# A change to a kernel

A Trainium2 kernel in Tile for eight cores. Each change is traced through the code before it is run; then its result is given, and at the end why.

## The inputs

From the reference program:

~~~python
D_MODEL = 1024
BATCH = 1
SEQ = 256
DEPTH = 2
GRID_W = 64
CTX_LEN = 256
N_MIXERS = 2
RET_HEADS = 4
RET_QK_DIM = D_MODEL // RET_HEADS
RET_V_DIM = 2 * D_MODEL // RET_HEADS
RET_CHUNK = 128
NAT_HEAD_DIM = 32
NAT_HEADS = D_MODEL // NAT_HEAD_DIM
NAT_WIN_ROWS = 8
NAT_WIN_COLS = 16
MLP_HIDDEN = 4 * D_MODEL
ROPE_BASE = 10000.0
LN_EPS = 1e-5
DN_ALPHA = (2.0 * DEPTH) ** 0.25
DN_BETA = (8.0 * DEPTH) ** -0.25
N_RET_LAYERS = (DEPTH + 1) // 2
N_NAT_LAYERS = DEPTH // 2
kernel_name = 'hybrid_retention_natten_dit'
_drawn_inputs = setup_float32
def setup_float32(seed: int = 0) -> dict:
    key = jax.random.key(0)
    ks = jax.random.split(key, 17)
    f32 = jnp.float32
    def nrm(k, shape, scale):
        return jax.random.normal(k, shape, f32) * scale
    qk_w = RET_HEADS * RET_QK_DIM
    v_w = RET_HEADS * RET_V_DIM
    base_decay = jnp.log(-jnp.log(1.0 - 2.0 ** (-5.0 - jnp.arange(RET_HEADS, dtype=f32))))
    return {
        'x': nrm(ks[0], (BATCH, SEQ, D_MODEL), 1.0),
        'c': nrm(ks[1], (BATCH, D_MODEL), 1.0),
        'ctx': nrm(ks[2], (BATCH, CTX_LEN, D_MODEL), 1.0),
        'c_ctx': nrm(ks[3], (D_MODEL,), 1.0),
        'ada_w': nrm(ks[4], (DEPTH, D_MODEL, 6 * D_MODEL), 0.5 * D_MODEL ** -0.5),
        'ada_b': nrm(ks[5], (DEPTH, 6 * D_MODEL), 0.02),
        'ret_w_in': nrm(ks[6], (N_RET_LAYERS, D_MODEL, 2 * qk_w + 2 * v_w), D_MODEL ** -0.5),
        'ret_w_o': nrm(ks[7], (N_RET_LAYERS, v_w, D_MODEL), DN_BETA * v_w ** -0.5),
        'ret_decay': base_decay + nrm(ks[8], (N_RET_LAYERS, 2, RET_HEADS), 0.1),
        'nat_w_in': nrm(ks[9], (N_NAT_LAYERS, D_MODEL, 3 * D_MODEL), D_MODEL ** -0.5),
        'nat_w_o': nrm(ks[10], (N_NAT_LAYERS, D_MODEL, D_MODEL), DN_BETA * D_MODEL ** -0.5),
        'nat_rpb': nrm(ks[11], (N_NAT_LAYERS, NAT_HEADS, 2 * NAT_WIN_ROWS - 1, 2 * NAT_WIN_COLS - 1), 0.1),
        'mlp_w1': nrm(ks[12], (DEPTH, D_MODEL, MLP_HIDDEN), D_MODEL ** -0.5),
        'mlp_w2': nrm(ks[13], (DEPTH, MLP_HIDDEN, D_MODEL), DN_BETA * MLP_HIDDEN ** -0.5),
        'ln_g': 1.0 + nrm(ks[14], (DEPTH, 2, D_MODEL), 0.02),
        'ln_b': nrm(ks[15], (DEPTH, 2, D_MODEL), 0.02),
    }
def setup_float32(seed=0):
    import zlib
    import numpy as np
    out = dict(_drawn_inputs(seed))
    spreads = {}
    factors = {'ada_b': 3.274, 'nat_rpb': 64.0}
    for name, (base, spread) in spreads.items():
        noise = np.random.default_rng([zlib.crc32(name.encode()), seed]).standard_normal(out[name].shape)
        drawn = base * np.exp(spread * noise) if base else spread * noise
        out[name] = jnp.asarray(drawn.astype(out[name].dtype))
    for name, factor in factors.items():
        out[name] = (out[name] * factor).astype(out[name].dtype)
    return out
def setup_inputs():
    return {k: jnp.asarray(v).astype(jnp.bfloat16) for k, v in setup_float32(0).items()}
~~~

## The kernel

This version passes the check below. Parts that the changes do not touch are left out, as marked.

~~~python
import numpy as np
import ml_dtypes
from concourse import mybir, bass
from concourse.libnrt import PhysicalAddress
BF = mybir.dt.bfloat16
F32 = mybir.dt.float32
ALU = mybir.AluOpType
ACT = mybir.ActivationFunctionType
AX = mybir.AxisListType
GROUPS = [list(range(8))]
ALPHA = (2.0 * 2) ** 0.25
EPS = 1e-5
# ... lines 13 to 47 left out
    same = (p[:, None] // 64 == p[None, :] // 64) & (p[:, None] % 16 == p[None, :] % 16)
# ... lines 49 to 60 left out
    same = (j2[:, None] == j2[None, :]) & (t2[:, None] == t2[None, :])
# ... lines 62 to 71 left out
def kernel(tc, ins, outs):
# ... lines 73 to 84 left out
    with contextlib.ExitStack() as es:
        cst = es.enter_context(tc.sbuf_pool(name="cst", bufs=1))
# ... lines 87 to 92 left out
        def bank(shape, dt=F32, nm="bank"):
            return psp.tile(shape, dt, name=nm, tag="bank")
# ... lines 95 to 97 left out
        V, S_, P_, T_ = nc.vector, nc.scalar, nc.gpsimd, nc.tensor
        wz = cst.tile([128, 512], BF, name="wz")
# ... lines 100 to 104 left out
        epsc = cst.tile([128, 1], F32, name="epsc")
        V.memset(epsc[:], EPS)
        pad = cst.tile([64, 128], BF, name="pad")
        V.memset(pad[:], 0.0)
        class Block:
# ... lines 110 to 124 left out
            def send(self, src, out=None, **kw):
                dst, sem = self.dsts[self.n], self.cc.sems[self.n]
                self.n += 1
                i = self.cc.remote_dma_broadcast_einops(dst[:] if out is None else out(dst), src, remote_sem=sem, **kw)
# ... lines 129 to 144 left out
        mf1 = cst.tile([128, 2, 8, 6], F32, name="mf1")
        og = act.tile([128, 8, 256], BF, name="og")
        kvp = act.tile([128, 1536], BF, name="kvp")
        mf0 = [cst.tile([128, 2, 8, nb], F32, name=f"mf0{nb}") for nb in (2, 4)]
        dsts = [mf0[0], kvp, mf0[1]]
        rct = {}
        for nm in ("c0", "hc0", "c1", "hc1", "m00", "m01", "mf", "he0", "m10", "m11", "he1", "n0", "n1", "hn", "f0", "f1"):
# ... lines 152 to 155 left out
            else:
                rct[nm] = rc_tile(nm, "rc" + nm)
                dsts += [rct[nm][:, 0:512], rct[nm][:, 512:1028]] if nm in ("c0", "m11", "n0", "n1", "f0", "f1") else [rct[nm]]
        xb = Block(0, *dsts, og[0:64], og[64:128])
        xb.p2p()
        cvec = cst.tile([128, 2, 8], BF, name="cvec")
        S_.dma_start(out=cvec[:, 0], in_=ins["c"][0].rearrange("(p k) -> p k", p=128))
        S_.dma_start(out=cvec[:, 1], in_=ins["c_ctx"][:].rearrange("(p k) -> p k", p=128))
# ... lines 164 to 167 left out
        ab0a = cst.tile([128, 2], BF, name="ab0a")
        S_.dma_start(out=ab0a[:], in_=ins["ada_b"][0][bass.ds(pid_a * 256, 256)].rearrange("(b p) -> p b", p=128))
        cid = cst.tile([128, 128], BF, name="cid")
        S_.dma_start(out=cid[:], in_=bfc[:, 0:128])
        ident = cid[:]
        cb = cst.tile([128, 1187], BF, name="cb")
        fl = cst.tile([128, 576], F32, name="fl")
# ... lines 175 to 184 left out
        th = cst.tile([128, 2, 8], F32, name="th")
        S_.activation(th[:], cvec[:], ACT.Exp, scale=-1.0)
        V.tensor_scalar(out=th[:], in0=th[:], scalar1=1.0, scalar2=None, op0=ALU.add)
        V.reciprocal(th[:], th[:])
        scv = cst.tile([128, 8, 2], BF, name="scv")
        V.tensor_tensor(out=scv[:].rearrange("p k v -> p v k"), in0=th[:], in1=cvec[:], op=ALU.mult)
        fc = cst.tile([128, 708], F32, name="fc")
        diff, hm, blk, aid = fc[:, 0:128], fc[:, 128:132], fc[:, 132:260], fc[:, 260:388]
        dec = cst.tile([128, 2], BF, name="dec")
        S_.dma_start(out=dec[:], in_=ins["ret_decay"][0].rearrange("a b -> b a").broadcast_to([128, 2]))
# ... lines 195 to 200 left out
        def ada_send(ps, ab, nb, nm):
            mine = cst.tile([128, 2, nb], F32, name=f"mm{nm}")
# ... lines 203 to 206 left out
        ps = ada_mm(aw0a, 2)
        mod0, ev0 = ada_send(ps, ab0a[:], 2, "0a")
        kv = act.tile([128, 1536], BF, name="kv", tag="kv")
        ij = cst.tile([64, 12, 2, 4, 16], BF, name="ij")
        for j in range(2):
            P_.tensor_copy(ij[:, :, j], ident[0:64, 0:48].rearrange("p (g c) -> p g c", c=4).unsqueeze(3).broadcast_to([64, 12, 4, 16]))
# ... lines 213 to 216 left out
        rope = cst.tile([128, 257], F32, name="rope")
# ... lines 218 to 225 left out
        ab0b = cst.tile([128, 4], BF, name="ab0b")
        xT = act.tile([128, 2, 8, 128], BF, name="xT", tag="t4a")
        hT0 = act.tile([128, 2, 8, 128], BF, name="hT0", tag="t4b")
        for s in range(2):
# ... lines 230 to 234 left out
            else:
                S_.copy(xT[:, s], pt[:])
            warm(2)
        nc.sync.dma_start(out=aw0b[:], in_=adw[0][:, :, bass.ds(pid * 512 + 2048, 512)])
        S_.dma_start(out=ab0b[:], in_=ins["ada_b"][0][bass.ds(pid_a * 512 + 2048, 512)].rearrange("(b p) -> p b", p=128))
        warm(4)
        op1 = cst.tile([128, 2, 8], F32, name="op1")
        V.tensor_scalar(out=op1[:], in0=mod0[:, :, 8:16], scalar1=1.0, scalar2=None, op0=ALU.add)
        for s in range(2):
            for k in range(8):
                if k not in (1, 4, 7):
                    V.tensor_scalar(out=hT0[:, s, k], in0=xT[:, s, k], scalar1=op1[:, s, k:k + 1], scalar2=mod0[:, s, k:k + 1], op0=ALU.mult, op1=ALU.add)
                else:
                    S_.activation(hT0[:, s, k], xT[:, s, k], ACT.Identity, scale=op1[:, s, k:k + 1], bias=mod0[:, s, k:k + 1])
        lam = cst.tile([128, 2], F32, name="lam")
        S_.activation(lam[:], dec[:], ACT.Exp)
        P_.tensor_scalar(out=lam[:], in0=lam[:], scalar1=-1.0, scalar2=None, op0=ALU.mult)
        lf, lb = lam[:, 0:1], lam[:, 1:2]
        sm = cst.tile([128, 12], F32, name="sm")
        P_.tensor_tensor(out=sm[:, 0:1], in0=lf, in1=J, op=ALU.mult)
        P_.tensor_scalar(out=sm[:, 1:2], in0=J, scalar1=-1.0, scalar2=1.0, op0=ALU.mult, op1=ALU.add)
        P_.tensor_tensor(out=sm[:, 1:2], in0=sm[:, 1:2], in1=lb, op=ALU.mult)
        P_.tensor_tensor(out=sm[:, 2:3], in0=sm[:, 0:1], in1=sm[:, 1:2], op=ALU.subtract)
        P_.tensor_tensor(out=sm[:, 3:4], in0=sm[:, 0:1], in1=sm[:, 1:2], op=ALU.add)
        P_.tensor_scalar(out=sm[:, 3:4], in0=sm[:, 3:4], scalar1=128.0, scalar2=None, op0=ALU.mult)
        P_.tensor_scalar(out=sm[:, 4:6], in0=lam[:], scalar1=256.0, scalar2=None, op0=ALU.mult)
        P_.tensor_scalar(out=sm[:, 6:7], in0=J, scalar1=256.0, scalar2=128.0, op0=ALU.mult, op1=ALU.add)
        P_.tensor_scalar(out=sm[:, 7:8], in0=J, scalar1=-256.0, scalar2=384.0, op0=ALU.mult, op1=ALU.add)
        P_.tensor_tensor(out=sm[:, 6:8], in0=sm[:, 6:8], in1=lam[:], op=ALU.mult)
        P_.tensor_scalar(out=sm[:, 8:9], in0=lb, scalar1=-1.0, scalar2=None, op0=ALU.mult)
        nlb = sm[:, 8:9]
        msk = act.tile([128, 2, 2, 128], F32, name="msk", tag="msk")
# ... lines 267 to 269 left out
        P_.tensor_scalar(out=dpos, in0=diff, scalar1=0.0, scalar2=None, op0=ALU.max)
        P_.tensor_scalar(out=dneg, in0=diff, scalar1=0.0, scalar2=None, op0=ALU.min)
        def masks_act():
            S_.activation(e[0], dpos, ACT.Exp, scale=lf)
            S_.activation(e[1], dneg, ACT.Exp, scale=nlb)
            S_.activation(e[2], diff, ACT.Exp, scale=lf, bias=sm[:, 4:5])
            S_.activation(e[3], diff, ACT.Exp, scale=nlb, bias=sm[:, 5:6])
            S_.activation(e[4], diff, ACT.Exp, scale=lf, bias=sm[:, 6:7])
            S_.activation(e[5], diff, ACT.Exp, scale=nlb, bias=sm[:, 7:8])
            S_.activation(msk[:, 1, 0], diff, ACT.Exp, scale=sm[:, 2:3], bias=sm[:, 3:4])
        def masks_pool():
            P_.affine_select(out=e[0], in_=e[0], pattern=[[1, 128]], compare_op=ALU.is_ge, fill=0.0, base=0, channel_multiplier=-1)
            P_.affine_select(out=e[1], in_=e[1], pattern=[[-1, 128]], compare_op=ALU.is_ge, fill=0.0, base=0, channel_multiplier=1)
            P_.tensor_tensor(out=msk[:, 0, 0], in0=e[0], in1=e[1], op=ALU.add)
            P_.tensor_tensor(out=msk[:, 0, 1], in0=e[2], in1=e[3], op=ALU.add)
            P_.tensor_tensor(out=msk[:, 1, 1], in0=e[4], in1=e[5], op=ALU.add)
# ... lines 286 to 290 left out
        def proj(s, w, n=512, mid=None):
            ps = bank([128, n], nm="ps_proj")
            for k in range(8):
                if mid is not None and k in mid:
                    mid[k]()
# ... lines 296 to 314 left out
        psk = proj(0, wqk[:, :, 1], 256)
        ps = proj(1, wqk[:, :, 1], 256)
        S_.activation(qkb[:, 1, 1], ps[:], ACT.Copy)
        psq = proj(0, wqk[:, :, 0], 256)
        ps = proj(1, wqk[:, :, 0], 256)
        S_.copy(qkb[:, 1, 0], ps[:])
        rope_lat(psk, 1)
        rope_lat(psq, 0)
        ps = proj(0, wv[:])
        S_.copy(vv[:, 0], ps[:])
# ... lines 325 to 327 left out
        ps = proj(1, wv[:])
# ... lines 329 to 334 left out
        def silu_gate(ps):
            tg = tmp.tile([128, 512], F32, name="tg")
            S_.activation(tg[:], ps[:], ACT.Exp, scale=-1.0)
            S_.activation(tg[:], tg[:], ACT.Ln, bias=1.0)
            S_.activation(tg[:], tg[:], ACT.Exp, scale=-1.0)
# ... lines 340 to 356 left out
        lng = cst.tile([128, 4, 256], BF, name="lng")
        lnb = cst.tile([128, 4, 256], BF, name="lnb")
        def load_ln(n):
            for j in range(2):
                for t_, nm in ((lng, "ln_g"), (lnb, "ln_b")):
                    v = ins[nm].rearrange("a b (c f) -> c (a b) f", c=4)
                    src = v[:, n].unsqueeze(1).broadcast_to([4, 16, 256]) if n < 3 else v[:, n].unsqueeze(0).broadcast_to([16, 4, 256])
                    P_.dma_start(out=t_[64 * j:64 * j + 64, n], in_=src)
# ... lines 365 to 367 left out
        def load_w1(l, dep=None):
            w = wts.tile([128, 8, 512], BF, name=f"w1_{l}", tag=("w10", "wqk")[l])
            d = nc.sync.dma_start(out=w[:], in_=ins["mlp_w1"][l].rearrange("(k p) n -> p k n", p=128))
            if dep is not None:
                after(d, dep)
            w1.append(w)
        def load_w2(l, dep=None):
            w = wts.tile([128, 4, 1024], BF, name=f"w2_{l}", tag=("w20", "wv")[l])
            d = nc.sync.dma_start(out=w[:], in_=ins["mlp_w2"][l].rearrange("(e p) n -> p e n", p=128))
            if dep is not None:
# ... lines 378 to 383 left out
        def mod_rows(l, parts, gates):
            mb = cst.tile([128, 64], BF, name=f"modbf{l}")
# ... lines 386 to 390 left out
        def mod_rows2(l, mb):
            pt = bank([64, 128], BF, nm="ps_modT")
            T_.transpose(pt[:], mb[:], ident)
            rows = cst.tile([64, 128], BF, name=f"modrows{l}")
            V.tensor_copy(rows[:], pt[:])
            return rows
        def row_pair(rows, x):
            ps = bank([128, 2, 2, 128], nm="ps_rows")
            for n in range(2):
                for u in range(2):
                    T_.matmul(ps[:, n, u], lhsT=ij[:, 2 * (x + n) + u].rearrange("p j c t -> p (j c t)"), rhs=rows[:], start=True, stop=True)
            return ps[:].rearrange("p n u f -> p n (u f)")
# ... lines 403 to 410 left out
        def gate_cp(pss, nm, tag=None):
            t_ = cst.tile([128, 1024], BF, name=nm, tag=tag or nm)
            for n in range(2):
                S_.copy(t_[:, 512 * n:512 * n + 512], pss[n][:].rearrange("p i f -> p (i f)"))
# ... lines 415 to 427 left out
        def sel_r(j):
            return fc[:, 388:516] if j is None else fc[:, 516 + 64 - 64 * j:516 + 192 - 64 * j]
        def rstd_chain(out, var):
            S_.activation(out, var, ACT.Ln, bias=epsc[:])
            S_.activation(out, out, ACT.Exp, scale=-0.5)
        S = act.tile([128, 2, 3, 128], BF, name="S", tag="S")
        def scores(o, kt):
# ... lines 435 to 439 left out
            V.scalar_tensor_tensor(out=S[:, o, 0:2], in0=ps[:, 0:2], scalar=1.0 / 16.0, in1=msk[:, o], op0=ALU.mult, op1=ALU.mult)
            V.scalar_tensor_tensor(out=S[:, o, 2], in0=ps[:, 2], scalar=1.0 / 16.0, in1=msk[:, o, 0], op0=ALU.mult, op1=ALU.mult)
# ... lines 442 to 445 left out
        class LN:
# ... lines 447 to 453 left out
            def pre(self):
                nm = self.nm
                self.axs = act.tile([128, 2], F32, name=f"axs{nm}")
                P_.memset(self.axs[:, 1:2], 0.0)
                j_ = tmp.tile([128, 256], BF, name="axj")
                V.tensor_scalar(out=j_[:], in0=self.ax, scalar1=ALPHA, scalar2=0.0, op0=ALU.mult, op1=ALU.add, accum_out=self.axs[:, 0:1])
            def begin(self):
                self.ps = bank([128, 256], nm="ps_red")
                if self.sums:
                    self.pm = bank([128, 3], nm="ps_st")
                    T_.matmul(self.pm[:, 0:2], lhsT=blk, rhs=self.axs[:], start=True, stop=False)
                if self.bf:
                    T_.matmul(self.ps[:], lhsT=cb[:, 736:864], rhs=self.ax, start=True, stop=False)
                    T_.matmul(self.ps[:], lhsT=cb[:, 864:992], rhs=self.ax, start=False, stop=False)
                else:
                    T_.matmul(self.ps[:], lhsT=aid, rhs=self.ax, start=True, stop=False)
# ... lines 470 to 483 left out
            def s2(self):
# ... lines 485 to 495 left out
            def n1(self, A):
                self.t_ = tmp.tile([128, 256], F32, name="lnt")
                V.scalar_tensor_tensor(out=self.t_[:], in0=self.ps[:], scalar=self.tot[:, 0:1], in1=A, op0=ALU.subtract, op1=ALU.mult)
            def n2(self, B):
                self.hb = act.tile([128, 256], BF, name=f"hb{self.nm}", tag=f"hb{self.ti}")
                for u in range(2):
                    f = slice(128 * u, 128 * u + 128)
                    V.scalar_tensor_tensor(out=self.hb[:, f], in0=self.t_[:, f], scalar=self.tot[:, 3:4], in1=B[:, f], op0=ALU.mult, op1=ALU.add)
            def resid(self, li):
                nm = self.nm
                z = act.tile([128, 256], F32, name=f"z{nm}", tag=f"z{self.ti}")
                V.tensor_scalar(out=z[:], in0=self.ps[:], scalar1=self.tot[:, 0:1], scalar2=self.tot[:, 3:4], op0=ALU.subtract, op1=ALU.mult)
                P_.tensor_tensor(out=z[:], in0=z[:], in1=lng[:, li], op=ALU.mult)
                P_.tensor_tensor(out=z[:], in0=z[:], in1=lnb[:, li], op=ALU.add)
                return z[:]
            def tr(self):
                self.pt = [bank([128, 128], BF, nm="ps_hT") for u in range(2)]
                for u in range(2):
                    T_.transpose(self.pt[u][:], self.hb[:, 128 * u:128 * u + 128], ident)
# ... lines 515 to 535 left out
        def on_tr(s):
# ... lines 537 to 540 left out
            S_.copy(o_[:], pt[:])
            onT.append(o_)
        def ab(nm, pair, li, mid=None):
            a_ = cst.tile([128, 256], F32, name=f"A{nm}", tag=f"A{nm[-1]}")
            b_ = cst.tile([128, 256], F32, name=f"B{nm}", tag=f"B{nm[-1]}")
            V.scalar_tensor_tensor(out=a_[:], in0=pair[:, 1], scalar=1.0, in1=lng[:, li], op0=ALU.add, op1=ALU.mult)
            if mid is not None:
                mid()
# ... lines 549 to 572 left out
        lc[0].pre()
# ... lines 574 to 578 left out
        def y_mm(s, n, mid=None):
            ps = bank([128, 512], nm="ps_y")
            for e4 in range(4):
                if mid is not None and e4 == 2:
                    mid()
# ... lines 584 to 596 left out
        ab1 = cst.tile([128, 6], BF, name="ab1")
# ... lines 598 to 602 left out
        rp0 = row_pair(rows0, 0)
        lc[0].begin()
        gt2 = [gate_row(rows0, 40, "g2_0")]
        lc[0].add(rcs[0], sel_c, sel_r(None), True)
        AB0 = [ab("00", rp0, 0, lc[0].s1)]
        on_tr(1)
        gmm = gate_mm(rows0, 56)
        lc[0].s2()
        gt2.append(gate_cp(gmm, "g2_1"))
        rp1 = row_pair(rows0, 2)
        lc[0].s3()
        gmm = gate_mm(rows0, 48)
        lc[0].n1(AB0[0][0][:])
        lc[0].n2(AB0[0][1][:])
        gt1.append(gate_cp(gmm, "g1_1"))
        psy0 = y_mm(1, 0, lc[0].tr)
        hT1[0] = lc[0].send(xb)
        load_ln(3)
        psy1 = y_mm(1, 1)
        y_ev(1, 0, psy0)
        evy1 = y_ev(1, 1, psy1)
        rcs.append(xb.a2a(ys[1], False))
        load_w2(0, evy1)
        load_aw1(6, 8)
        nwin = ins["nat_w_in"][0].rearrange("(k p) n -> p k n", p=128)
        nw = wts.tile([128, 3, 8, 128], BF, name="nw", tag="wg")
        nwo = wts.tile([128, 1024], BF, name="nwo", tag="wo")
        def load_nw(i, dep=None):
            d = nc.sync.dma_start(out=nw[:, i], in_=nwin[:, :, bass.ds(pid * 128 + 1024 * i, 128)])
            if dep is not None:
                after(d, dep)
        load_nw(1)
        ax1[0] = lc[0].resid(0)
        AB0.append(ab("01", rp1, 0))
        lc[1].begin()
        def rhs_k(hT, kk):
            return hT[kk // 4][:, :, :, kk % 4, :].rearrange("p r j t -> p j r t")
        def fblk(kk):
            return 2 * (kk % 4) + kk // 4
        def mlp1(l, hT, uT, m, mid=None):
            ps = bank([128, 2, 8, 16], nm="ps_u")
            for kk in range(8):
                if mid is not None and kk == 4:
                    mid()
                T_.matmul(ps[:], lhsT=w1[l][:, fblk(kk), 128 * m:128 * m + 128], rhs=rhs_k(hT, kk), start=(kk == 0), stop=(kk == 7))
            return square_relu(ps, uT, m)
        def square_relu(ps, uT, m):
            p_ = ps[:].rearrange("p j r t -> p (j r t)")
            ru = tmp.tile([128, 256], F32, name="ru")
            S_.activation(ru[:], p_, ACT.Relu)
            return V.tensor_tensor(out=uT[:, m].rearrange("p j r t -> p (j r t)"), in0=ru[:], in1=ru[:], op=ALU.mult)
        def mlp1_halves(l, hT, uT, mids):
            ps = [bank([128, 2, 8, 16], nm="ps_u") for m in range(4)]
            for u in range(2):
                for m in range(4):
                    if (u, m) in mids:
                        mids[u, m]()
                    for kk in range(4 * u, 4 * u + 4):
                        T_.matmul(ps[m][:], lhsT=w1[l][:, fblk(kk), 128 * m:128 * m + 128], rhs=rhs_k(hT, kk), start=(kk == 0), stop=(kk == 7))
                    if u == 1:
                        square_relu(ps[m], uT, m)
        def mlp2_mm(l, uT, j, mid=None):
            ps = [bank([128, 512], nm="ps_y2") for n in range(2)]
            for n, ms in ((0, (0, 1, 2)), (1, (0, 1, 2)), (0, (3,)), (1, (3,))) if j == 0 else ((0, (0, 1, 2, 3)), (1, (0, 1, 2, 3))):
                if mid is not None and ms == (3,) and n == 0:
                    mid()
                for m in ms:
                    T_.matmul(ps[n][:], lhsT=uT[:, m, j].rearrange("p r t -> p (r t)"), rhs=w2[l][:, m, 512 * n:512 * n + 512], start=(m == 0), stop=(m == 3))
            return ps
        def mlp2_ev(ps, ys, j, gt, sums=True, halves=False):
            for n in range(2):
                if not sums:
                    ev = V.tensor_tensor(out=ys[:, j, 512 * n:512 * n + 512], in0=ps[n][:], in1=gt[:, 512 * n:512 * n + 512], op=ALU.mult)
                    continue
                ev = V.scalar_tensor_tensor(out=ys[:, j, 512 * n:512 * n + 512], in0=ps[n][:], scalar=1.0, in1=gt[:, 512 * n:512 * n + 512], op0=ALU.mult, op1=ALU.mult, accum_out=row_sum(ys[:, j], n))
                if halves:
                    xb.half(ys[:, j], n)
            return ev
        def mlp2(l, uT, ys, j, gt, sums=True, halves=False):
            return mlp2_ev(mlp2_mm(l, uT, j), ys, j, gt, sums, halves)
        def new_u(nm):
            return act.tile([128, 4, 2, 8, 16], BF, name=f"uT{nm}", tag=f"uT{int(nm) % 2}")
        def new_ys(nm, tag):
            return act.tile([128, 2, 1028], BF, name=f"ysm{nm}", tag=tag)
        uT = [new_u("0"), new_u("1")]
        ysm = [new_ys("m00", "t4b"), new_ys("m01", "t4a")]
        def lc1a():
            lc[1].add(rcs[1], sel_c, sel_r(None), True)
            lc[1].s1()
        def lc1():
            lc[1].s2()
            lc[1].s3()
            lc[1].n1(AB0[1][0][:])
            lc[1].n2(AB0[1][1][:])
        mlp1_halves(0, hT1[0], uT[0], {(1, 1): lc1a})
        lc1()
        rcm = [[None] * 2, [None] * 2]
        ps0 = mlp2_mm(0, uT[0], 0)
        lc[1].tr()
        hT1[1] = lc[1].send(xb)
        mlp2_ev(ps0, ysm[0], 0, gt2[0], False)
        rcm[0][0] = xb.a2a(ysm[0][:, 0], False)
        ev01 = mlp2(0, uT[0], ysm[0], 1, gt2[0], False)
        rcm[0][1] = xb.a2a(ysm[0][:, 1], False)
        ax1[1] = lc[1].resid(0)
        pada = ada_mm(aw1, 6)
        mm1 = cst.tile([128, 2, 6], F32, name="mm1")
        V.tensor_tensor(out=mm1[:], in0=pada[:].rearrange("p b v -> p v b"), in1=ab1[:].unsqueeze(1).broadcast_to([128, 2, 6]), op=ALU.add)
        xb.send(mm1[:], repeat="R p v b -> S p v R b")
        mod1 = mf1[:].rearrange("p v r b -> p v (r b)")
        biasr = act.tile([128, 2, 4, 4, 64], BF, name="biasr", tag="t4e")
        for r in range(4):
            src = bass.AP(pad_dram, r * 16 * 128, [[1, 64], [128, 16], [1, 64]])
            d = nc.sync.dma_start(out=biasr[64 * (r % 2): 64 * (r % 2) + 64, r // 2].rearrange("p h i k -> p (h i) k"), in_=src)
            if r == 0:
                after(d, ev01)
        def bias_mask(j):
            b = biasr[:, j].rearrange("p h i k -> p (h i) k")
            P_.tensor_tensor(out=b, in0=b, in1=neg, op=ALU.add)
        le = [LN("e0", ax1[0], 0), LN("e1", ax1[1], 1, sums=True)]
        hT2 = [None] * 2
        mb1 = mod_rows(1, [(0, mod1[:, 0, 0:16]), (16, mod1[:, 1, 0:16]), (32, mod1[:, 0, 24:40])],
                         (48, mod1[:, 0:1].rearrange("p v (n i) -> p v n i", n=6)[:, :, 2::3]))
        evu = mlp1(0, hT1[1], uT[1], 0)
        load_nw(0, evu)
        load_nw(2)
        nc.sync.dma_start(out=nwo[:], in_=ins["nat_w_o"][0])
        mlp1(0, hT1[1], uT[1], 1)
        m2 = []
        mlp1(0, hT1[1], uT[1], 2, lambda: m2.append(mod_rows2(1, mb1)))
        rows1 = m2[0]
        AB1 = [ab("10", row_pair(rows1, 0), 1)]
        le[0].begin()
        for j in range(2):
            le[0].add(rcm[0][j], lambda c, j=j: sel_e(c, j), sel_r(j), j == 1)
        le[0].s1()
        def le0():
            le[0].s2()
            le[0].s3()
            le[0].n1(AB1[0][0][:])
            le[1].pre()
            le[0].n2(AB1[0][1][:])
        mlp1(0, hT1[1], uT[1], 3)
        bias_mask(0)
        le0()
        pse = mlp2_mm(0, uT[1], 0)
        le[0].tr()
        hT2[0] = le[0].send(xb)
        mlp2_ev(pse, ysm[1], 0, gt2[1])
        rcm[1][0] = xb.a2a(ysm[1][:, 0])
        mlp2(0, uT[1], ysm[1], 1, gt2[1], halves=True)
        rcm[1][1] = rct["m11"]
        rp11 = row_pair(rows1, 2)
# ... lines 756 to 766 stand in the diff
        def nat_proj(i, s, mid=None, at=0):
            ps = bank([128, 2, 8, 16], nm="ps_nat")
            for kk in range(8):
                if kk == at and mid is not None:
                    mid()
                T_.matmul(ps[:], lhsT=nw[:, i, fblk(kk)], rhs=rhs_k(hT2[s], kk), start=(kk == 0), stop=(kk == 7))
            return ps[:].rearrange("p j r t -> p (j r t)")
        def nat_v(s, ps=None):
            ps = nat_proj(2, s) if ps is None else ps
            vT = tmp.tile([128, 256], BF, name="vT")
            S_.copy(vT[:], ps)
            return vT
        def nat_vt(s, vT, eng):
            pt = bank([128, 2, 128], BF, nm="ps_vT")
            for j in range(2):
                T_.transpose(pt[:, j], vT[:, 128 * j:128 * j + 128], ident)
            eng.tensor_copy(vN[:, 2 * s:2 * s + 2, :, 0:32], pt[:].rearrange("p j (h d) -> p j h d", h=4))
        nmx = act.tile([128, 2, 2, 4], F32, name="nmx")
        nmb = act.tile([128, 2, 4], BF, name="nmb")
        cmb = act.tile([128, 2, 2, 4], F32, name="cmb")
        mn = act.tile([128, 2, 4], F32, name="mn")
        SC, Ps, PTs = {}, {}, {}
        Pall = act.tile([128, 4, 2, 256], BF, name="Pall0", tag="t4b")
        PTc = act.tile([128, 4, 2, 2, 128], BF, name="PTc", tag="t4a")
        pso = {}
        def score(j, hp, s, mid=None):
            ps = bank([128, 2, 256], nm="ps_sn")
            for i in range(2):
# ... lines 795 to 801 stand in the diff
        def smax(j, hp, s):
            V.tensor_reduce(out=nmx[:, j, s, 2 * hp:2 * hp + 2], in_=SC[j, hp, s][:], axis=AX.X, op=ALU.max, negate=True)
        def sexp(j, hp, s):
            Pm = Pall[:, 2 * j + hp]
            for i in range(2):
                h = 2 * hp + i
                S_.activation(Pm[:, i], SC[j, hp, s][:, i], ACT.Exp, bias=nmx[:, j, s, h:h + 1])
            Ps[j, hp, s] = Pm
        def ptr(j, hp, s, eng):
            pt = bank([128, 4, 128], BF, nm="ps_pT")
            for i in range(2):
                for k in range(2):
                    T_.transpose(pt[:, 2 * i + k], Ps[j, hp, s][:, i, 128 * k:128 * k + 128], ident)
            PT = act.tile([128, 4, 128], BF, name=f"PT{j}{hp}{s}", tag=f"PT{2 * j + hp}")
            if eng is not S_:
                eng.tensor_copy(PT[:], pt[:])
            else:
                S_.copy(PT[:], pt[:])
            PTs[j, hp, s] = PT
        def diag(j, hp):
            dg = tmp.tile([128, 2, 128], BF, name="dg")
            for i in range(2):
                V.tensor_scalar(out=dg[:, i], in0=ident, scalar1=nmx[:, j, 1, 2 * hp + i:2 * hp + i + 1], scalar2=None, op0=ALU.mult)
            return dg
# ... lines 826 to 833 stand in the diff
                pso[j, s] = bank([128, 4, 33], nm="ps_on")
            for i in range(2):
                h = 2 * hp + i
                for k in range(2):
                    w = PTs[j, hp, 0][:, 2 * i + k] if s == 0 else PTc[:, 2 * j + hp, k, i]
                    T_.matmul(pso[j, s][:, h], lhsT=w, rhs=vN[:, 2 * s + k, h], start=(k == 0), stop=(k == 1))
        ysn = new_ys("n", "t4c")
        rcn = [None] * 2
        ol = act.tile([128, 2, 4, 33], F32, name="ol", tag="kv")
        def comb(j):
            V.tensor_copy(nmb[:, j], nmx[:, j, 1])
            V.tensor_tensor(out=mn[:, j], in0=nmx[:, j, 0], in1=nmb[:, j], op=ALU.min)
            V.tensor_tensor(out=cmb[:, j, 0], in0=mn[:, j], in1=nmx[:, j, 0], op=ALU.subtract)
            V.tensor_tensor(out=cmb[:, j, 1], in0=mn[:, j], in1=nmb[:, j], op=ALU.subtract)
            S_.activation(cmb[:, j], cmb[:, j], ACT.Exp)
        oc = act.tile([128, 2, 4, 33], F32, name="oc", tag="qkb")
# ... lines 850 to 857 stand in the diff
            V.tensor_tensor(out=ob[:].rearrange("p (h d) -> p h d", h=4), in0=oc[:, j, :, 0:32], in1=rs[:, j].unsqueeze(2).broadcast_to([128, 4, 32]), op=ALU.mult)
            return ob
        def nat_o2(j, ob):
            pt = bank([128, 128], BF, nm="ps_obT")
            T_.transpose(pt[:], ob[:], ident)
            oT = act.tile([128, 128], BF, name=f"oT{j}")
            (S_.copy if j == 0 else V.tensor_copy)(oT[:], pt[:])
            return oT
        def nat_out(j, oT):
            for n in range(2):
                ps = bank([128, 512], nm="ps_yn")
                T_.matmul(ps[:], lhsT=oT[:], rhs=nwo[:, 512 * n:512 * n + 512], start=True, stop=True)
                if n == 1:
                    V.tensor_scalar(out=ysn[:, j, 512:1024], in0=ps[:], scalar1=1.0, scalar2=0.0, op0=ALU.mult, op1=ALU.add, accum_out=row_sum(ysn[:, j], 1))
                else:
                    S_.activation(ysn[:, j, 0:512], ps[:], ACT.Copy, accum_out=row_sum(ysn[:, j], 0))
                xb.half(ysn[:, j], n)
            rcn[j] = rct[f"n{j}"]
        pairs = [(0, 0), (0, 1), (1, 0), (1, 1)]
        le[1].begin()
        def e1_add(j):
            le[1].add(rcm[1][j], lambda c, j=j: sel_e(c, j), sel_r(j), j == 1)
# ... lines 880 to 898 stand in the diff
            smax(j, hp, 0)
            sexp(j, hp, 0)
        load_w1(1, le[1].ev)
        load_w2(1)
        nc.sync.dma_start(out=cb[:, 992:1187], in_=bfc[:, 992:1187])
        nc.sync.dma_start(out=fl[:], in_=lastc[:, :])
        P_.tensor_tensor(out=nwo[:], in0=nwo[:], in1=g1n[:], op=ALU.mult)
        psk, psv = [bank([128, 2, 8, 16], nm="ps_nat") for i in range(2)]
        def ctx_proj(i, ps, u):
# ... lines 908 to 960 stand in the diff
        for j in range(2):
            ln.add(rcn[j], lambda c, j=j: sel_e(c, j), sel_r(j), j == 1)
        ln.s1()
        warm(1)
        ln.s2()
        ln.s3()
        ln.n1(AB2[0][:])
        ln.n2(AB2[1][:])
        warm(6)
        ln.tr()
        hT3 = ln.send(xb)
        ax3 = ln.resid(2)
        lf_ = LN("f", ax3, 0)
        lf_.pre()
        warm(6)
        u3 = new_u("2")
        ys3 = new_ys("m1", "t4d")
        mlp1_halves(1, hT3, u3, {})
        fps, fpm = [], []
        fmv = act.tile([128, 1], F32, name="fmv")
        ftot, fhb = act.tile([128, 4], F32, name="ftot"), act.tile([128, 256], BF, name="fhb")
        axm = act.tile([128, 1], F32, name="axm")
        def sel_f(c, j):
            o = 992 + 67 - 64 * j - c
            return cb[:, o:o + 128]
        def fin_begin(j):
            h = slice(64 * j, 64 * j + 64)
            fps.append(bank([128, 256], nm="ps_f"))
            fpm.append(bank([128, 4], nm="ps_fst"))
            T_.matmul(fps[j][h], lhsT=fl[:, h], rhs=ax3, start=True, stop=False)
            if j == 0:
                T_.matmul(fpm[0][:, 3:4], lhsT=fl[:, 128:256], rhs=lf_.axs[:, 0:1], start=True, stop=True)
                V.tensor_copy(axm[:], fpm[0][:, 3:4])
        def fin_add(j):
            h = slice(64 * j, 64 * j + 64)
            for c in range(4):
                T_.matmul(fps[j][h], lhsT=sel_f(c, j)[:, h], rhs=rc3[j][:, 256 * c:256 * c + 256], start=False, stop=(c == 3))
            o = 384 + 64 - 64 * j
            T_.matmul(fpm[j][h, 0:2], lhsT=fl[:, o:o + 128][:, h], rhs=row_sums(rc3[j]), start=True, stop=True)
        def fin_stats(j):
            h = slice(64 * j, 64 * j + 64)
            m, t_ = fpm[j], ftot
            sq = tmp.tile([128, 256], BF, name="sqs")
            S_.activation(sq[h], fps[j][h], ACT.Square, accum_out=fmv[h])
            V.tensor_scalar(out=t_[h, 0:1], in0=m[h, 0:1], scalar1=m[h, 1:2], scalar2=axm[h], op0=ALU.add, op1=ALU.add)
            V.tensor_scalar(out=t_[h, 1:2], in0=t_[h, 0:1], scalar1=t_[h, 0:1], scalar2=-1.0, op0=ALU.mult, op1=ALU.mult)
        def fin_mean(j):
            h = slice(64 * j, 64 * j + 64)
            T_.matmul(fpm[j][h, 2:3], lhsT=fl[h, 256:384][:, h], rhs=fmv[h], start=True, stop=True)
        def fin_norm(j):
            h = slice(64 * j, 64 * j + 64)
            m, t_ = fpm[j], ftot
            V.tensor_scalar(out=t_[h, 2:3], in0=m[h, 2:3], scalar1=t_[h, 1:2], scalar2=0.0, op0=ALU.add, op1=ALU.max)
            S_.activation(t_[h, 3:4], t_[h, 2:3], ACT.Ln, bias=epsc[h])
            S_.activation(t_[h, 3:4], t_[h, 3:4], ACT.Exp, scale=-0.5)
            x = tmp.tile([128, 256], F32, name="lnt")
            V.scalar_tensor_tensor(out=x[h], in0=fps[j][h], scalar=t_[h, 0:1], in1=lng[h, 3], op0=ALU.subtract, op1=ALU.mult)
            return x
        def fin_send(j, x):
            h, t_ = slice(64 * j, 64 * j + 64), ftot
            V.scalar_tensor_tensor(out=fhb[h], in0=x[h], scalar=t_[h, 3:4], in1=lnb[h, 3], op0=ALU.mult, op1=ALU.add)
            xb.send(fhb[h], repeat="R p f -> S p R f")
        rc3 = []
        for j in range(2):
            mlp2(1, u3, ys3, j, g2n, halves=True)
            rc3.append(rct[f"f{j}"])
        fin_begin(0)
        fin_add(0)
        fin_stats(0)
        fin_begin(1)
        fin_mean(0)
        x0 = fin_norm(0)
        fin_add(1)
        fin_send(0, x0)
        fin_stats(1)
        fin_mean(1)
        fin_send(1, fin_norm(1))
        ov = outs[0][0].rearrange("(j r t) (c f) -> j (t c) r f", j=2, r=8, c=4)
        for j in range(2):
            nc.sync.dma_start(out=ov[j], in_=og[64 * j:64 * j + 64])
~~~

## The check

Each version is built for the chip and then run in the instruction-level simulator with its race detector on. The run must end, and the outputs must be finite and agree with the reference within bounds. A version can fail by a data race, a semaphore race, a deadlock, NaN or inf, wrong values, a read of memory that it has not written, or a refusal by the build. The simulator fills memory that was never written with NaN and refuses most reads of bytes that still belong to an earlier tile. Tile gives a tile its slot at its first write; tiles of one tag take their slots in the order in which the code first writes them, while other ready work may be reordered; a deadlock over slots is found when the kernel is built.

## Change 1, to the kernel above

~~~diff
--- before.py
+++ after.py
@@ -756,11 +756,10 @@
         g1n = gate_row(rows1, 48, "g1n", "g1_0")
         AB1.append(ab("11", rp11, 1))
         bias_mask(1)
+        ax2 = le[0].resid(1)
         kN = act.tile([128, 2, 256], BF, name="kN", tag="qT")
         vN = act.tile([128, 4, 4, 33], BF, name="vN", tag="S")
         P_.memset(vN[:, :, :, 32:33], 1.0)
-        qz = act.tile([128, 4, 256], BF, name="qz", tag="msk")
-        P_.memset(qz[:], 0.0)
         qs = act.tile([128, 256], BF, name="qs")
         ones = cst.tile([128, 128], BF, name="ones")
         P_.memset(ones[:], 1.0)
@@ -795,7 +794,7 @@
                 h = 2 * hp + i
                 if mid is not None and i == 1:
                     mid()
-                T_.matmul(ps[:, i], lhsT=qz[:, h, 128 * j:128 * j + 128], rhs=kN[:, s], start=True, stop=(s == 1))
+                T_.matmul(ps[:, i], lhsT=qs[32 * h:32 * h + 32, 128 * j:128 * j + 128], rhs=kN[32 * h:32 * h + 32, s], start=True, stop=(s == 1))
                 if s == 0:
                     T_.matmul(ps[:, i], lhsT=flip, rhs=biasr[:, j, h].rearrange("p i k -> p (i k)"), start=False, stop=True)
             SC[j, hp, s] = ps
@@ -826,8 +825,11 @@
         def score_t(j, hp, dg):
             ps = bank([128, 2, 2, 128], nm="ps_st")
             for k in range(2):
-                T_.matmul(ps[:, k], lhsT=kN[:, 1, 128 * k:128 * k + 128], rhs=qz[:, 2 * hp:2 * hp + 2, 128 * j:128 * j + 128], start=True, stop=False)
-                T_.matmul(ps[:, k], lhsT=ones[:], rhs=dg[:], start=False, stop=True)
+                for i in range(2):
+                    h = 2 * hp + i
+                    d = slice(32 * h, 32 * h + 32)
+                    T_.matmul(ps[:, k, i], lhsT=kN[d, 1, 128 * k:128 * k + 128], rhs=qs[d, 128 * j:128 * j + 128], start=True, stop=False)
+                    T_.matmul(ps[:, k, i], lhsT=ones[:], rhs=dg[:, i], start=False, stop=True)
             S_.activation(PTc[:, 2 * j + hp], ps[:], ACT.Exp)
         def pv(j, hp, s):
             if (j, s) not in pso:
@@ -850,8 +852,10 @@
         rs = act.tile([128, 2, 4], F32, name="rs")
         def weigh(s, j):
             V.tensor_tensor(out=(ol, oc)[s][:, j], in0=pso[j, s][:], in1=cmb[:, j, s].unsqueeze(2).broadcast_to([128, 4, 33]), op=ALU.mult)
-        def nat_o1(j):
+        def nat_o1(j, mid=None):
             weigh(1, j)
+            if mid is not None:
+                mid()
             V.tensor_tensor(out=oc[:, j], in0=ol[:, j], in1=oc[:, j], op=ALU.add)
             V.reciprocal(rs[:, j], oc[:, j, :, 32])
             ob = act.tile([128, 128], BF, name=f"ob{j}")
@@ -880,19 +884,15 @@
         e1_add(0)
         e1_add(1)
         le[1].s1()
-        psk = nat_proj(1, 0, le[1].s2, 5)
+        psq = nat_proj(0, 0, le[1].s2, 3)
         le[1].s3()
+        S_.activation(qs[:], psq, ACT.Copy, scale=32 ** -0.5)
+        psk = nat_proj(1, 0)
+        le[1].n1(AB1[1][0][:])
         S_.copy(kN[:, 0], psk)
-        psq = nat_proj(0, 0)
-        S_.activation(qs[:], psq, ACT.Copy, scale=32 ** -0.5)
-        le[1].n1(AB1[1][0][:])
         le[1].n2(AB1[1][1][:])
-        pvl = nat_proj(2, 0, le[1].tr, 7)
+        le[1].tr()
         hT2[1] = le[1].send(xb)
-        vT = nat_v(0, pvl)
-        for h in range(4):
-            V.tensor_copy(qz[32 * h:32 * h + 32, h], qs[32 * h:32 * h + 32, :])
-        ax2 = le[0].resid(1)
         ln = LN("n", ax2, 0, sums=True)
         for j, hp in pairs:
             score(j, hp, 0)
@@ -908,53 +908,46 @@
             for kk in range(4 * u, 4 * u + 4):
                 T_.matmul(ps[:], lhsT=nw[:, i, fblk(kk)], rhs=rhs_k(hT2[1], kk), start=(kk == 0), stop=(kk == 7))
         ctx_proj(1, psk, 0)
+        ctx_proj(1, psk, 1)
+        V.tensor_copy(kN[:, 1], psk[:].rearrange("p j r t -> p (j r t)"))
+        vT = nat_v(0)
+        ptr(0, 0, 0, V)
+        for j, hp in pairs:
+            score(j, hp, 1)
+            smax(j, hp, 1)
         nat_vt(0, vT, V)
-        ptr(0, 0, 0, V)
-        ctx_proj(1, psk, 1)
-        S_.copy(kN[:, 1], psk[:].rearrange("p j r t -> p (j r t)"))
         ptr(0, 1, 0, S_)
-        score(0, 0, 1)
-        smax(0, 0, 1)
-        score(0, 1, 1)
-        smax(0, 1, 1)
-        dg00 = diag(0, 0)
+        dgs = [diag(0, 0), diag(0, 1)]
         ctx_proj(2, psv, 0)
-        score(1, 0, 1)
-        smax(1, 0, 1)
-        dg01 = diag(0, 1)
-        score_t(0, 0, dg00)
         ctx_proj(2, psv, 1)
+        score_t(0, 0, dgs[0])
         vT = nat_v(1, psv[:].rearrange("p j r t -> p (j r t)"))
-        score(1, 1, 1)
-        smax(1, 1, 1)
         comb(0)
-        score_t(0, 1, dg01)
+        score_t(0, 1, dgs[1])
         ptr(1, 0, 0, S_)
-        dg10 = diag(1, 0)
+        dgs = [diag(1, 0), diag(1, 1)]
+        nat_vt(1, vT, V)
         pv(0, 0, 0)
         pv(0, 1, 0)
-        nat_vt(1, vT, V)
-        score_t(1, 0, dg10)
-        dg11 = diag(1, 1)
+        score_t(1, 0, dgs[0])
         ptr(1, 1, 0, V)
-        score_t(1, 1, dg11)
+        score_t(1, 1, dgs[1])
         comb(1)
         weigh(0, 0)
         pv(0, 0, 1)
         pv(0, 1, 1)
-        ob0 = nat_o1(0)
         pv(1, 0, 0)
         pv(1, 1, 0)
-        weigh(0, 1)
+        ln.pre()
+        ob0 = nat_o1(0, lambda: weigh(0, 1))
         pv(1, 0, 1)
         pv(1, 1, 1)
+        ln.begin()
+        rp2 = row_pair(rows1, 4)
         oT0 = nat_o2(0, ob0)
         ob1 = nat_o1(1)
-        ln.pre()
-        ln.begin()
-        rp2 = row_pair(rows1, 4)
+        nat_out(0, oT0)
         oT1 = nat_o2(1, ob1)
-        nat_out(0, oT0)
         nat_out(1, oT1)
         AB2 = ab("20", rp2, 2)
         g2n = gate_row(rows1, 56, "g2n", "g1_1")
~~~

### Trace

1. Hunks in order.
   - Hunk 1: `ax2 = le[0].resid(1)` moves up (tag `z0`); `qz` (tag `msk`) and its memset go.
   - Hunk 2: `score` contracts 32 rows, `qs[32*h:32*h+32]` against `kN[32*h:32*h+32, s]`, into one bank `ps_sn`.
   - Hunk 3: `score_t` becomes four 32-row matmuls and four `ones` matmuls in bank `ps_st`.
   - Hunk 4: `nat_o1` takes `mid`.
   - Hunk 5: the q projection comes first, `le[1].tr()` stands alone, the `nat_v(0)` and `qz` copies leave, and `resid` goes.
   - Hunk 6: context projection, score, transpose, `pv`, `comb`, `weigh`, `ln.pre`, `ln.begin` and `nat_out` are reordered; the `kN[:, 1]` copy moves to Vector.

2. Moved `resid`. Does it read anything not yet made? It reads `le[0].ps`, `le[0].tot` and `lng`/`lnb` row 1. The call `le0()` with `s2`, `s3` and `n1` stands earlier in the text, just after `mlp1(0, hT1[1], uT[1], 3)`. The new `z` takes tag `z0`, whose earlier holder by the printed names is `ax1[0]`; its reader `le[0].begin()` is also earlier. Tile tracks the release from those accessors. The `ps` bank is even freed sooner. Nothing is left open here.

3. Removal of `qz`. Its uses were in `score`, `score_t`, the memset and the four copies, and all are replaced. `qs` is written by `S_.activation(qs[:], psq, ACT.Copy, scale=32 ** -0.5)` before the first `score(j, hp, 0)`; `kN[:, 0]` by `S_.copy(kN[:, 0], psk)`, also before. `kN[:, 1]` is written by `V.tensor_copy(kN[:, 1], ...)` before `score(j, hp, 1)`. Every row read is written under its own name.

4. Arithmetic of the replacement. `qz[:, h]` was zero outside rows 32h to 32h+31, so the 128-row product equals the 32-row product. Shapes: `score` has stationary [32, 128] and moving [32, 256], giving [128, 256]. `score_t` has stationary [32, 128] and moving [32, 128], giving `ps[:, k, i]` at [128, 128]. Operands start at partitions 0, 32, 64 and 96, which the Trainium skill's TensorE page admits as tile rows, and both operands of a matmul start at the same one. As algebra the values agree.

5. Accumulation flags. In `score_t`, for k=0, i=0, the head matmul starts and `ones` adds; then i=1 starts and clears the bank's bits. The earlier group has already finished its two matmuls, so the clearing harms no data. The last trip k=1, i=1 is the same. This closes on the program order of each group.

6. Where the new matmuls sit in the array. With 32 contraction rows, head h occupies row tile 32h. Take `score(0, 0, 1)`: `ps = bank([128, 2, 256])` is 2 x 256 x 4 = 2048 bytes, exactly one bank. With s=1 there is no `flip` matmul. So i=0 (h=0) issues row tile 0 into bytes 0 to 1023 of all 128 partitions, and the next TensorE matmul written by this call, i=1 (h=1), issues row tile 32 into bytes 1024 to 2047 of the same bank and the same four quadrants.

7. Does anything order those two writes? They read disjoint rows of `qs` and `kN` and write disjoint columns, and no `mid` is passed. The TensorE page states that matmuls on different row tiles run concurrently, starting about 4 ns apart, while 256 columns take over 100 ns to stream. Program order of starts and ends does not keep their writes apart in time. The PSUM page states that different row tiles may not access one bank at once, that software must synchronise them, and that two such writes to one bank and quadrant raise a collision at four or more fp32 columns per matmul; here there are 256.

8. Could Tile supply the wait? For two TensorE instructions in one tile it gives queue order only, and that is stated as insufficient across row tiles; the remedy it names is a separate PSUM tile per row tile. Here both heads share one `ps`. No printed line adds a dependency between them. The suspicion is therefore followed through to a fault.

9. Other trips. `score(0, 1, 1)` pairs row tiles 64 and 96; `score(1, 0, 1)` pairs 0 and 32; `score(1, 1, 1)` pairs 64 and 96. All four s=1 calls carry the same pair. In s=0 calls and in `score_t`, a 128-row `flip` or `ones` matmul stands between the two row tiles and uses all row groups, so those places are less clear; the finding does not need them.

10. Remaining order in hunk 6, on vector and bank slots. `smax(j, hp, 1)` follows each `score`, so those banks are released in turn. `diag(0, 0)` and `diag(0, 1)` are two `dg` tiles live at once, as `dg00` and `dg01` were: `dg01` was written before `score_t(0, 0, dg00)`. The `dgs` pair for j=1 follows both `score_t` reads for j=0. No new excess is seen there.

11. `pv(0, 0, 0)` reads `vN` after `nat_vt(0, vT, V)`, and `pv(0, 0, 1)` after `nat_vt(1, vT, V)`. `weigh(0, 0)` follows `comb(0)`, and `weigh(0, 1)` inside `nat_o1(0, ...)` follows `comb(1)`. `nat_o1(1)` then finds `ol[:, 1]` written. `nat_out(0)` still precedes `nat_out(1)`, so the sequence of `xb` destinations is kept; `le[1].send(xb)` stays ahead of them.

12. The moved `ln.begin()` has `ln.pre()` before it, so `axs` is written. The number of banks in the pool stands in lines left out, so no slot total can be formed; no printed line shows a cycle.

13. Weighing. Data flow, shapes and values hold. The fault met is the pair of adjacent row-tiled matmuls of `score(j, hp, 1)` in one bank with nothing but queue order between them. It arises in every such call unless other TensorE work happens to be scheduled between. The expected failure is the race detector reporting a PSUM bank conflict. The remaining doubt is whether the detector models concurrent row tiles.

Verdict before the run: it fails with a data race (chance of passing: 23 in 100).

### Result

The version failed with a data race.

~~~text
concourse.bass_interp.WorkerRaceCondition: Worker process crashed during simulation: 1 (exit code 1), 2 (exit code 1), 3 (exit code 1), 4 (exit code 1), 5 (exit code 1), 6 (exit code 1), 7 (exit code 1), 8 (exit code 1)
Worker 1 raised bass_rust.PsumBankConflict: PSUM bank conflict (core 0): PE WRITE(ps_sn_1285) and the earlier PE WRITE(ps_sn_1285) both use PSUM bank 0, partitions 0-31, and nothing orders them: the earlier instruction is PE instruction #909 and engine PE is only synchronized with PE instructions through #903. PSUM collision: two Tensor Engine matmuls from different row tiles (stationary operands at SBUF partitions 0 and 32, tiling mode 32x128) write the same PSUM bank quadrant (partitions 0-127 and 0-127) without ordering. The PE array runs different row tiles of one tiling mode concurrently; [cut]
Prior Instruction I-1286 :  PE Matmult wait:S[Activation_88]>=63 out=[dt.float32@ps_sn_1285_set:[[512, 128], [1, 256]]] in=[dt.bfloat16@kN_1207_set:[[512, 32], [1, 256]], dt.bfloat16@qs_1210_set:[[256, 32], [1, 128]]] start_tensor_calc=True stop_tensor_calc=False tile_size=(32, 128) tile_position=(0, 0) ldweights=False  layer=timed_kernel
Current Instruction I-1288 :  PE Matmult out=[dt.float32@ps_sn_1285_set+256:[[512, 128], [1, 256]]] in=[dt.bfloat16@kN_1207_set+16384:[[512, 32], [1, 256]], dt.bfloat16@qs_1210_set+8192:[[256, 32], [1, 128]]] start_tensor_calc=True stop_tensor_calc=False tile_size=(32, 128) tile_position=(32, 0) ldweights=False  layer=timed_kernel
Prior Instruction Traceback:
File "kernel.py", line 898, in kernel
score(j, hp, 0)
File "kernel.py", line 797, in score
T_.matmul(ps[:, i], lhsT=qs[32 * h:32 * h + 32, 128 * j:128 * j + 128], rhs=kN[32 * h:32 * h + 32, s], start=True, stop=(s == 1))
~~~

## Trying a fix

Steps 6 to 8 found the fault: I-1286 and I-1288 are heads 0 and 1, row tiles 0 and 32, in one `ps_sn`. The prior call is `score(j, hp, 0)`, so the `flip` step 9 left unclear orders nothing. `score_t` repeats the slip; each head needs its own bank.

~~~diff
--- before.py
+++ after.py
@@ -790,20 +790,21 @@
         pso = {}
         def score(j, hp, s, mid=None):
-            ps = bank([128, 2, 256], nm="ps_sn")
+            ps = [bank([128, 256], nm="ps_sn") for i in range(2)]
             for i in range(2):
                 h = 2 * hp + i
                 if mid is not None and i == 1:
                     mid()
-                T_.matmul(ps[:, i], lhsT=qs[32 * h:32 * h + 32, 128 * j:128 * j + 128], rhs=kN[32 * h:32 * h + 32, s], start=True, stop=(s == 1))
+                T_.matmul(ps[i][:], lhsT=qs[32 * h:32 * h + 32, 128 * j:128 * j + 128], rhs=kN[32 * h:32 * h + 32, s], start=True, stop=(s == 1))
                 if s == 0:
-                    T_.matmul(ps[:, i], lhsT=flip, rhs=biasr[:, j, h].rearrange("p i k -> p (i k)"), start=False, stop=True)
+                    T_.matmul(ps[i][:], lhsT=flip, rhs=biasr[:, j, h].rearrange("p i k -> p (i k)"), start=False, stop=True)
             SC[j, hp, s] = ps
         def smax(j, hp, s):
-            V.tensor_reduce(out=nmx[:, j, s, 2 * hp:2 * hp + 2], in_=SC[j, hp, s][:], axis=AX.X, op=ALU.max, negate=True)
+            for i in range(2):
+                V.tensor_reduce(out=nmx[:, j, s, 2 * hp + i:2 * hp + i + 1], in_=SC[j, hp, s][i][:], axis=AX.X, op=ALU.max, negate=True)
         def sexp(j, hp, s):
             Pm = Pall[:, 2 * j + hp]
             for i in range(2):
                 h = 2 * hp + i
-                S_.activation(Pm[:, i], SC[j, hp, s][:, i], ACT.Exp, bias=nmx[:, j, s, h:h + 1])
+                S_.activation(Pm[:, i], SC[j, hp, s][i][:], ACT.Exp, bias=nmx[:, j, s, h:h + 1])
             Ps[j, hp, s] = Pm
         def ptr(j, hp, s, eng):
@@ -824,12 +825,13 @@
             return dg
         def score_t(j, hp, dg):
-            ps = bank([128, 2, 2, 128], nm="ps_st")
+            ps = [bank([128, 2, 128], nm="ps_st") for i in range(2)]
             for k in range(2):
                 for i in range(2):
                     h = 2 * hp + i
                     d = slice(32 * h, 32 * h + 32)
-                    T_.matmul(ps[:, k, i], lhsT=kN[d, 1, 128 * k:128 * k + 128], rhs=qs[d, 128 * j:128 * j + 128], start=True, stop=False)
-                    T_.matmul(ps[:, k, i], lhsT=ones[:], rhs=dg[:, i], start=False, stop=True)
-            S_.activation(PTc[:, 2 * j + hp], ps[:], ACT.Exp)
+                    T_.matmul(ps[i][:, k], lhsT=kN[d, 1, 128 * k:128 * k + 128], rhs=qs[d, 128 * j:128 * j + 128], start=True, stop=False)
+                    T_.matmul(ps[i][:, k], lhsT=ones[:], rhs=dg[:, i], start=False, stop=True)
+            for i in range(2):
+                S_.activation(PTc[:, 2 * j + hp, :, i], ps[i][:], ACT.Exp)
         def pv(j, hp, s):
             if (j, s) not in pso:
~~~

No bank now receives two 32-row tiles while both are live. A score or transposed score holds two banks instead of one, and its readers follow within the same call or the next one or two, so a slot deadlock looks unlikely. Each bank still mixes a 32-row tile with the 128-row `flip` or `ones`; the message limits the collision to one tiling mode. That mixture, and a later fault so far hidden, are the remaining risks. Chance of passing: 77 in 100.

The patched version passed the check.

The run confirms that a bank per head satisfies the detector and closes no slot cycle; it was not run on a chip. This cures the fault and keeps the 32-row contractions, at two banks per call instead of one. The `score_t` hunk was not run alone. "Each bank still mixes a 32-row tile with the 128-row `flip` or `ones`" is false for s=1 scores, which have neither. "Orders nothing" is shown for the detector only.

## Why change 1 failed

The rule, on the Trainium skill's PSUM page, is that different row tiles may not write one bank and quadrant at once, and that software must order them. Before the change, zero-padded `qz` gave every contraction in `score` and `score_t` 128 rows, so neither function issued a second row tile.

The page measured error 1004 for such writes. The s=1 calls, where no `flip` intervenes, would risk it on a chip; whether `flip` separates the reported pair there is not run.

The trace in hindsight. Steps 6 to 8 decided it, and they hold, but they argue from the s=1 pair and not from the reported I-1286 and I-1288. Step 13 is false in "The fault met is the pair of adjacent row-tiled matmuls of `score(j, hp, 1)`": the first met is `score(0, 0, 0)`, with `flip` written between the two heads. Its "unless other TensorE work happens to be scheduled between" is false for the detector as well, since `flip` is such work. The doubt whether the detector models concurrent row tiles is settled: it does. The failing run did not reach the s=1 pairs or `score_t`. Step 2's tag and step 12's pool rest partly on left-out lines. The patched version keeps the reordering of steps 10 to 12, with two banks per score call, so those places closed in the check.

To carry over. When a zero-padded 128-row matmul is cut to 32-row slices, check whether slices at different start partitions write one PSUM bank and quadrant; queue order, even with a 128-row matmul written between them, did not satisfy the check.
